# A change to a kernel

A Trainium2 kernel in raw Bass. Each change is traced through the code before it is run; then its result is given, and at the end why.

## The inputs

From the reference program:

~~~python
D_MODEL = 1024
BATCH = 1
SEQ = 128
DEPTH = 1
DEC_BATCH = 1
DEC_SEQ = 1024
PAST_LEN = 128
GRID_W = 64
POS_BASE = 10000.0
EPS = 1e-6
N_MOD = 6
N_DIR = 2
D_MIX = D_MODEL
D_ML = D_MIX // 2
N_ML_HEADS = 4
ML_HEAD = D_ML // N_ML_HEADS
ML_CHUNK = 64
N_GATE = N_DIR * 2 * N_ML_HEADS
D_RG = D_MIX - D_ML
N_RG_BLOCKS = 8
RG_BLOCK = D_RG // N_RG_BLOCKS
RG_C = 8.0
CONV_W = 4
CONV_PAD_LEFT = 2
D_IN = 4 * D_ML + N_GATE + 2 * D_RG
N_EXPERTS = 64
TOP_K = 8
N_GROUPS = 8
TOPK_GROUPS = 4
D_EXPERT = 256
D_SHARED = 256
ROUTED_SCALE = 2.5
MOE_BLOCK = 128
kernel_name = 'hybrid_mlstm_rglru_moe_diffusion_step'
~~~

The reference program's inputs, by name, type and shape:

~~~text
x_prompt: float32 [1, 128, 1024]
x_sample: float32 [1, 1024, 1024]
c: float32 [1, 1024]
state_mlstm_C: float32 [1, 1, 2, 4, 128, 128]
state_mlstm_n: float32 [1, 1, 2, 4, 128]
state_mlstm_m: float32 [1, 1, 2, 4]
state_rglru_h: float32 [1, 1, 2, 512]
c_ctx: float32 [1024]
w_ada: float32 [1, 1024, 6144]
b_ada: float32 [1, 6144]
norm1: float32 [1, 1024]
w_in: float32 [1, 1024, 3088]
mlstm_gate_bias: float32 [1, 2, 2, 4]
mlstm_norm: float32 [1, 512]
rg_conv_w: float32 [1, 4, 512]
rg_conv_b: float32 [1, 512]
rg_wa: float32 [1, 2, 8, 64, 64]
rg_ba: float32 [1, 2, 512]
rg_wx: float32 [1, 2, 8, 64, 64]
rg_bx: float32 [1, 2, 512]
rg_lambda: float32 [1, 2, 512]
rg_norm: float32 [1, 512]
w_out: float32 [1, 1024, 1024]
norm2: float32 [1, 1024]
router_w: float32 [1, 1024, 64]
router_bias: float32 [1, 64]
exp_w1: float32 [1, 64, 1024, 256]
exp_w3: float32 [1, 64, 1024, 256]
exp_w2: float32 [1, 64, 256, 1024]
shared_w1: float32 [1, 1024, 256]
shared_w3: float32 [1, 1024, 256]
shared_w2: float32 [1, 256, 1024]
norm_final: float32 [1024]
~~~

## The kernel

This version passes the check below. Parts that the changes do not touch are left out, as marked.

~~~python
from contextlib import ExitStack
import concourse.bass as bass
from concourse import mybir
F32 = mybir.dt.float32
BF16 = mybir.dt.bfloat16
F32R = mybir.dt.float32r
I32 = mybir.dt.int32
ALU = mybir.AluOpType
ACT = mybir.ActivationFunctionType
AX = mybir.AxisListType.X
P = 128
D = 1024
KT = D // P
NCTX, NLAT = 128, 1024
N = NCTX + NLAT
NT = N // P
SPANS = [(0, NCTX), (NCTX, 512), (NCTX + 512, 512)]
SEGS = [(0, NCTX), (NCTX, NLAT)]
# ... lines 19 to 25 left out
BIG = 1e30
NE, NGRP, DE = 64, 8, 256
# ... lines 28 to 43 stand in the diff
    c = np.zeros((P, C_END), np.float32)
    c[:, C_ID:C_ID + P] = np.eye(P)
    c[:, C_TRI:C_TRI + P] = p[:, None] < p[None, :]
    c[:, C_IOTA:C_IOTA + P] = p[None, :]
    c[:, C_NEGF:C_NEGF + P] = np.where(p[:, None] <= p[None, :], 0.0, -BIG)
    c[:, C_NEGB:C_NEGB + P] = np.where(p[:, None] >= p[None, :], 0.0, -BIG)
# ... lines 50 to 60 stand in the diff
    quarter = D // 4
    omega = (1.0 / (10000.0 ** (np.arange(quarter, dtype=np.float32) / np.float32(quarter)))).astype(np.float32)
    ra = np.arange(NLAT // 64, dtype=np.float32)[:, None] * omega
# ... lines 64 to 69 stand in the diff
        self.eng, self.sem, self.n = eng, sem, 0
    def __call__(self, ins):
        self.n += 1
        ins.then_inc(self.sem, 1)
        self.eng.wait_ge(self.sem, self.n)
def feat(ap):
# ... lines 76 to 82 stand in the diff
        (m.rgnc[:, :], feat(a["rg_norm"][0])),
        (m.convb[:, :], feat(a["rg_conv_b"][0])),
# ... lines 85 to 97 left out
class Ring:
    def __init__(self, eng, banks, done, free):
        self.eng, self.banks, self.done, self.free, self.n = eng, banks, done, free, 0
    def fill(self):
        if self.n >= len(self.banks):
            self.eng.wait_ge(self.free, self.n - len(self.banks) + 1)
        return self.banks[self.n % len(self.banks)]
    def filled(self, ins):
        ins.then_inc(self.done, 1)
        self.n += 1
    def drain(self):
        self.eng.wait_ge(self.done, self.n + 1)
        return self.banks[self.n % len(self.banks)]
    def drained(self, ins):
        ins.then_inc(self.free, 1)
        self.n += 1
# ... lines 114 to 123 left out
def stage_norm1(nc, a, m):
    with ExitStack() as ctx:
        sb = lambda name, shape, dt=F32: ctx.enter_context(nc.sbuf_tensor(name, shape, dt))
        sem = lambda name: ctx.enter_context(nc.semaphore(name))
# ... lines 128 to 155 left out
        full, free = sem("full1"), sem("free1")
        mod_row = sem("mod_row")
        dch = sem("dve_chain1")
# ... lines 159 to 248 left out
        def _(act):
# ... lines 250 to 269 left out
            for kind, t in seq:
# ... lines 271 to 287 left out
                else:
# ... lines 289 to 293 left out
                    for g in range(4):
                        ins = act.activation(m.g4[:, g, t * P:(t + 1) * P], bank[0:H, g * P:(g + 1) * P],
# ... lines 296 to 339 left out
def stage_rglru(nc, a, o, m):
    with ExitStack() as ctx:
        sb = lambda name, shape, dt=F32: ctx.enter_context(nc.sbuf_tensor(name, shape, dt))
        sem = lambda name: ctx.enter_context(nc.semaphore(name))
# ... lines 344 to 347 left out
        xc, tr, ti, aa, sq, hb = (sb(f"rg_{n}", [P, N]) for n in ("xc", "tr", "ti", "aa", "sq", "hb"))
        rows = sb("rows", [P, 2, N])
# ... lines 350 to 360 left out
        full, free = sem("full2"), sem("free2")
        dch, ach, pch = sem("dve_chain2"), sem("act_chain2"), sem("pool_chain2")
# ... lines 363 to 373 left out
        starts = [0, NCTX + 3]
        block = ctx.enter_context(nc.Block())
# ... lines 376 to 381 stand in the diff
                sp.dma_start(wg[g % NWG][:, :, :], w_in[:, :, groups[g]:groups[g] + 256]).then_inc(s_win[g % NWG], 16)
                if g == 0:
# ... lines 384 to 390 left out
            sp.dma_start(o[4][0, 0].rearrange("d h -> h d"), mfin[:, :], allow_slow_non_contiguous=True).then_inc(s_out, 16)
            sp.wait_ge(dir_done, 2 * RT)
# ... lines 393 to 398 stand in the diff
            pool.memset(xrp[:, :], 0.0).then_inc(zeroed, 1)
            pool.memset(rows[:, :, :], 0.0).then_inc(zeroed, 1)
# ... lines 401 to 457 left out
        def _(act):
# ... lines 459 to 463 left out
            def xr(i):
# ... lines 465 to 468 left out
                for t0, nt in SPANS:
                    bank = ring.drain()
                    s = 0 if t0 < NCTX else 1
                    at = starts[s] + 2 + (t0 - SEGS[s][0])
# ... lines 473 to 482 left out
            for i in range(RT):
                for d in range(2):
                    for k in range(2):
                        if k == 0 and (i or d):
                            act.wait_ge(dir_done, 2 * i + d)
                        for t0, nt in SPANS:
                            bank = ring.drain()
                            dst = (tr, ti)[k]
# ... lines 491 to 543 left out
        def _(dve):
# ... lines 545 to 562 left out
            def conv_tile(i):
                dve.wait_ge(free, NJ_TILE * i + 3 - (6 if i else 0) + (extra(i)))
                for s, (t0, nt) in enumerate(SEGS):
                    for j in range(4):
                        src = xrp[:, starts[s] + j:starts[s] + j + nt]
                        wj = m.convw[:, j, i:i + 1]
                        if j == 0:
                            ins = dve.tensor_scalar(xc[:, t0:t0 + nt], src, wj, m.convb[:, i:i + 1], ALU.mult, ALU.add)
# ... lines 571 to 665 left out
def stage_mlstm(nc, a, o, m):
    with ExitStack() as ctx:
        sb = lambda name, shape, dt=F32: ctx.enter_context(nc.sbuf_tensor(name, shape, dt))
        sem = lambda name: ctx.enter_context(nc.semaphore(name))
# ... lines 670 to 674 left out
        S = sb("S", [P, 2, 2, H, P + 1])
# ... lines 676 to 682 left out
        PS, PM, PX = m.banks[2], m.banks[3], m.banks[4:8]
        full, free = sem("full3"), sem("free3")
        dch = sem("dve_chain3")
# ... lines 686 to 699 left out
        U = len(units)
# ... lines 701 to 799 left out
        def _(act):
            ring = Ring(act, m.ring, full, free)
            for mt in range(2 * H):
                dst, scale = ((qT, 1.0), (kT, float(P) ** -0.5))[mt // H]
# ... lines 804 to 809 left out
            for n in range(-1, U + 1):
                fins = sum(u[2] for u in units[:max(n, 0)])
                if n + 1 < U:
# ... lines 813 to 819 left out
                    for h in range(H):
                        ins = act.activation(kw[:, h, :], bank[:, h * P:(h + 1) * P], ACT.Copy, scale=m.cols[:, j, 1, h:h + 1])
# ... lines 822 to 829 left out
                if n >= 1 and units[n - 1][2]:
                    c = units[n - 1][1]
                    bank = ring.drain()
                    for h in range(H):
                        ins = act.activation(m.yT[:, h, c * P:(c + 1) * P], bank[:, h * P:(h + 1) * P], ACT.Copy,
                                             scale=m.mlnc[:, h:h + 1])
                    ring.drained(ins)
                if 0 <= n < U and units[n][2]:
# ... lines 838 to 841 left out
                    for h in range(H):
                        ins = act.activation(sqs[:, :], hbuf[:, c, h, :], ACT.Square, accum_out=ss[:, h:h + 1])
# ... lines 844 to 846 left out
        def _(dve):
            link = Chain(dve, dch)
            fins = 0
            first = 3 * 2 * H + NT
            for n in range(-1, U + 1):
                if n + 1 < U:
# ... lines 853 to 857 left out
                    for h in range(H):
                        ins = dve.scalar_tensor_tensor(eb[(n + 1) % 2][:, h, :], PM[:, h * P:(h + 1) * P],
                                                       m.cols[:, j, 0, h:h + 1], m.neg[d], ALU.add, ALU.add)
                    ins.then_inc(logw, 1)
                if 0 <= n < U:
# ... lines 863 to 865 left out
                    for h in range(H):
                        ins = dve.tensor_scalar(nd[:, h, :], px(4 + h), m.cols[:, j, 2, h:h + 1], None, ALU.mult)
                    link(ins)
                    for h in range(H):
                        ins = dve.tensor_tensor(nd[:, h, :], nd[:, h, :], px(h), ALU.add)
                    link(ins)
                    for h in range(H):
                        st = S[:, seq, d, h, :]
                        ins = dve.scalar_tensor_tensor(st, st, m.decb[:, h, d, c:c + 1], px(8 + h), ALU.mult, ALU.add)
# ... lines 875 to 892 left out
                if 0 <= n < U and units[n][2]:
# ... lines 894 to 899 left out
                    hb = hbuf[:, c, :, :]
                    jobs = first + (min(n + 2, U)) + sum(u[2] for u in units[:n + 1]) + sum(u[2] for u in units[:max(n - 1, 0)])
                    dve.wait_ge(free, jobs)
                    link(dve.scalar_tensor_tensor(hb, ob[:, :, :], 1.0, hb, ALU.add, ALU.mult))
                    dve.tensor_tensor(hb, hb, rs[:, :].unsqueeze(2).to_broadcast([P, H, P]), ALU.mult).then_inc(y_ready, 1)
                    dve.wait_ge(y_ready, fins)
def stage_route(nc, a, m):
    with ExitStack() as ctx:
        sb = lambda name, shape, dt=F32: ctx.enter_context(nc.sbuf_tensor(name, shape, dt))
        sem = lambda name: ctx.enter_context(nc.semaphore(name))
# ... lines 910 to 919 left out
        sc, sbias, work, chosen = (sb(f"rt_{n}", [P, NE]) for n in ("sc", "sb", "work", "chosen"))
        ex = [sb(f"rt_ex{j}", [P, NE]) for j in range(2)]
        top = sb("rt_top", [P, NGRP, 8])
# ... lines 923 to 933 stand in the diff
        s_wo, s_in, s_x = sem("ld_wo"), sem("ld_route"), [sem(f"ld_x2_{j}") for j in range(2)]
# ... lines 935 to 940 left out
        def _(sp):
# ... lines 942 to 946 left out
            def store(t):
                rows = slice(t * P, (t + 1) * P)
                sp.wait_ge(x2_new, t + 1)
                sp.dma_start(m.x2[rows, :], x[t % 2][:, :]).then_inc(s_x2[t % 2], 16)
                sp.wait_ge(hn_new, t + 1)
                sp.dma_start(m.hn2[rows, :], hn[t % 2][:, :]).then_inc(s_hn[t % 2], 16)
# ... lines 953 to 955 left out
            for s in range(2):
                for dst, part in ((gate, 2), (shift, 3), (scale, 4)):
                    sp.dma_start(dst[s][:, :], m.mods[s:s + 1, part * D:(part + 1) * D].to_broadcast([P, D])).then_inc(s_in, 16)
                    n_in += 1
            sp.dma_start(n2row[:, :], a["norm2"].to_broadcast([P, D])).then_inc(s_in, 16)
            sp.dma_start(rw[:, :, :], a["router_w"][0].rearrange("(k p) n -> p k n", p=P)).then_inc(s_in, 16)
            sp.dma_start(rbias[:, :], a["router_bias"].to_broadcast([P, NE])).then_inc(s_in, 16)
# ... lines 963 to 972 left out
        def _(pool):
            pool.memset(zero[:, :], 0.0).then_inc(zero_set, 1)
            pool.wait_ge(zero_set, 1)
            pool.wait_ge(mixed, 2)
            for t in range(ROWS // P):
# ... lines 978 to 983 stand in the diff
            def mix(t):
# ... lines 985 to 1000 left out
            for t in range(NT):
# ... lines 1002 to 1011 left out
                pe.wait_ge(free, ring.n)
# ... lines 1013 to 1019 left out
            pe.wait_ge(picked, NT + 1)
# ... lines 1021 to 1027 stand in the diff
        def _(act):
# ... lines 1029 to 1035 stand in the diff
                    act.wait_ge(x2_sq, t)
                act.activation(sq[:, :], x[t % 2][:, :], ACT.Square, accum_out=ss[:, t:t + 1]).then_inc(x2_sq, 1)
                for half in range(2):
                    bank = ring.drain()
                    ring.drained(act.activation(hT[t % 2][:, 4 * half:4 * half + 4, :],
# ... lines 1041 to 1044 left out
                ring.drained(act.activation(ex[t % 2][:, :], bank[:, 0:NE], ACT.Exp, scale=-1.0))
                if t >= 1:
                    place_out(t - 1)
            place_out(NT - 1)
# ... lines 1049 to 1055 stand in the diff
            link(dve.tensor_copy(trib[:, :], m.tri))
            link(dve.tensor_copy(onesb[:, :], m.ones))
# ... lines 1058 to 1063 left out
            def residual(t):
# ... lines 1065 to 1067 left out
                if t >= 2:
                    dve.wait_ge(s_hn[t % 2], 16 * (t // 2))
                    dve.wait_ge(full, jobs(t - 2) + 2)
                h = hn[t % 2]
                for half in range(2):
                    c = slice(half * 512, (half + 1) * 512)
                    ins = dve.tensor_tensor(h[:, c], m.banks[2 + 2 * (t % 2) + half][:, :], gate[s][:, c], ALU.mult)
# ... lines 1075 to 1083 left out
            def jobs(t):
                return 3 * t + max(t - 1, 0)
            def pick(t):
                dve.wait_ge(free, jobs(t) + 3)
# ... lines 1088 to 1090 left out
                for g in range(NGRP):
                    ins = dve.max(top[:, g, :], sbias[:, g * 8:(g + 1) * 8])
# ... lines 1093 to 1104 left out
                mk = mask[:, t, :]
                link(dve.tensor_scalar(mk, chosen[:, :], BIG, None, ALU.is_equal))
# ... lines 1107 to 1127 stand in the diff
            link(dve.tensor_copy(nb[:, :], m.ones[:, 0:NE]))
            for j in range(1, NT):
                link(dve.scalar_tensor_tensor(nb[:, :], cnt[:, :], float(P * j), nb[:, :], ALU.is_gt, ALU.add))
            link(dve.tensor_tensor_scan(incl[:, :], m.ones[:, 0:NE], nb[:, :], 0.0, ALU.mult, ALU.add))
# ... lines 1132 to 1156 stand in the diff
        sem = lambda name: ctx.enter_context(nc.semaphore(name))
        w13 = sb("w13", [P, WSLOT, 2, KT, DE])
        w2 = sb("w2", [P, WSLOT, 2, D])
# ... lines 1160 to 1209 stand in the diff
                slot = e % WSLOT
                if r is not None:
# ... lines 1212 to 1219 left out
            def down_weights(e, r=None):
# ... lines 1221 to 1223 left out
                    p2 = wd[e]
                else:
# ... lines 1226 to 1237 stand in the diff
            def next_down(e, n, r=None):
                sp.wait_ge(down_done, ends(e - WSLOT, r))
                down_weights(e, r)
                sp.wait_ge(s_w2[e % WSLOT], 16 * n)
# ... lines 1242 to 1246 left out
            for e in range(WSLOT):
                sp.wait_ge(s_w[e], 32)
                sp.sem_inc(w_ready, 1)
# ... lines 1250 to 1265 left out
        @block.gpsimd
        def _(pool):
# ... lines 1268 to 1302 stand in the diff
            hold(gathered[0], n * 16 + 32)
# ... lines 1304 to 1316 stand in the diff
                    pe.wait_ge(xt_low, b)
                for k in range(KT):
                    mm = pe.transpose(b_turn[k // 4][:, (k % 4) * P:(k % 4 + 1) * P], xg[j][:, k:D:KT], m.ident)
# ... lines 1320 to 1327 stand in the diff
                    pe.wait_ge(h_done, b)
                (xh, xl), (wh, wl) = xT[j], wup[j]
# ... lines 1330 to 1333 left out
                mm.then_inc(up_done, 1)
            def turn_h(b, j):
                pe.wait_ge(h_done, b + 2)
                for i in range(2):
                    mm = pe.transpose(b_h[:, i * P:(i + 1) * P], hb[j][:, i:DE:2], m.ident)
                mm.then_inc(ht_out, 1)
            def down(b, j):
# ... lines 1341 to 1343 left out
                pe.wait_ge(ht_ready, b + 1)
                pe.wait_ge(y_act, b + 1)
                for half in range(2):
                    for i in range(2):
                        mm = pe.matmul(b_down[half][:, :], hT[:, i, :],
                                       w2[:, bass.ds(slot, 1), i, half * 512:(half + 1) * 512].rearrange("p s n -> p (s n)"),
                                       start=(i == 0), stop=(i == 1))
# ... lines 1351 to 1367 stand in the diff
        @block.scalar
        def _(act):
            def xt(b, j):
                act.wait_ge(turned, b + 1)
                if not (isinstance(b, int) and b < 2):
                    act.wait_ge(up_done, b - 1)
                act.activation(xT[j][0][:, 0:4, :], b_turn[0][:, :].rearrange("p (k n) -> p k n", k=4), ACT.Copy)
                act.activation(xT[j][0][:, 4:8, :], b_turn[1][:, :].rearrange("p (k n) -> p k n", k=4), ACT.Copy).then_inc(xt_ready, 1)
            def silu(b, j):
                act.wait_ge(up_done, b + 1)
                if not (isinstance(b, int) and b < 2):
                    act.wait_ge(h_done, b)
                act.activation(hs[j][:, :], b_up[j][:, 0:DE], ACT.Silu).then_inc(act_done, 1)
            def ht(b):
                act.wait_ge(ht_out, b + 2)
# ... lines 1383 to 1389 stand in the diff
                e = expert(act, b)
                act.wait_ge(w_ready, e + 1)
                if not (isinstance(b, int) and b < 2):
                    act.wait_ge(up_done, b - 1)
                for half in HALVES:
                    act.activation(part13(wup[j][0], half), raw13(e % WSLOT, half), ACT.Copy).then_inc(w_high, 1)
            n = pairs(act)
            act.sem_inc(y_act, 1)
# ... lines 1398 to 1402 left out
            with act.Fori(0, n) as r:
                for u in range(2):
                    ht(r * 2 + u)
                    high(r * 2 + (u + 2), u)
                    silu(r * 2 + (u + 1), 1 - u)
                    xt(r * 2 + (u + 2), u)
# ... lines 1409 to 1448 stand in the diff
                    dve.wait_ge(up_done, b - 1)
                for i in range(2):
# ... lines 1451 to 1495 stand in the diff
        sem = lambda name: ctx.enter_context(nc.semaphore(name))
        gate = [sb(f"gate6_{s}", [P, D]) for s in range(2)]
# ... lines 1498 to 1502 left out
        dch, x_new, x_sq, y_new = (sem(n) for n in ("dve_chain6", "x3_new", "x3_sq", "y_new"))
        block = ctx.enter_context(nc.Block())
        @block.sync
        def _(sp):
            for s in range(2):
                sp.dma_start(gate[s][:, :], m.mods[s:s + 1, 5 * D:6 * D].to_broadcast([P, D])).then_inc(s_in, 16)
            sp.dma_start(nfrow[:, :], a["norm_final"].unsqueeze(0).to_broadcast([P, D])).then_inc(s_in, 16)
            for t in range(NT):
# ... lines 1511 to 1513 left out
                sp.dma_start(y[t % 3][:, :], m.yacc[t * P:(t + 1) * P, :]).then_inc(s_x[t % 3], 16)
        @block.gpsimd
        def _(pool):
            for t in range(NT):
                pool.wait_ge(y_new, t + 1)
                dst = o[0][0] if t == 0 else o[1][0, (t - 1) * P:t * P, :]
                pool.dma_start(dst, x[t % 3][:, :]).then_inc(s_out[t % 3], 16)
# ... lines 1521 to 1552 left out
def program(nc, a, o):
    m = Bag()
    with ExitStack() as ctx:
        sb = lambda name, shape, dt=F32: ctx.enter_context(nc.sbuf_tensor(name, shape, dt))
        sem = lambda name: ctx.enter_context(nc.semaphore(name))
        dram = lambda name, shape: nc.dram_tensor(name, shape, F32, kind="Internal").ap()
        m.mods, m.x1, m.x2 = dram("mods_scratch", (2, 6 * D)), dram("x1_scratch", (N, D)), dram("x2_scratch", (N, D))
# ... lines 1560 to 1566 stand in the diff
        m.ones = m.cst[:, C_ONE:C_ONE + P]
        m.epsc = m.cst[:, C_EPS:C_EPS + 1]
        m.ld = sem("ld_small")
# ... lines 1570 to 1579 stand in the diff
            m.convw, m.h0c = sbm("convw", [P, 4, RT]), sbm("h0c", [P, 2, RT])
            m.lam, m.bgate = sbm("lam", [P, 2 * RT]), sbm("bgate", [P, 2, 2, RT])
# ... lines 1582 to 1593 left out
def kernel(**inputs):
    import numpy as np
    from concourse import bacc
    from concourse.bass_utils import run_bass_kernel_spmd
    nc = bacc.Bacc("TRN2", target_bir_lowering=False, num_devices=1)
    consts, pos_row, pos_col = shape_constants()
    data = {name: np.ascontiguousarray(inputs[name]) for name in INPUTS}
    data.update(consts=consts, pos_row=pos_row, pos_col=pos_col)
    arrays, a = {}, {}
    for name, x in data.items():
        arrays[f"in_{name}"] = x
        a[name] = nc.dram_tensor(f"in_{name}", x.shape, mybir.dt.from_np(x.dtype), kind="ExternalInput").ap()
    o = [nc.dram_tensor(f"out_{i}", s, F32, kind="ExternalOutput").ap() for i, s in enumerate(OUTPUTS)]
# ... lines 1607 to 1609 left out
~~~

## The check

Each version is built for the chip and then run in the instruction-level simulator with its race detector on. The run must end, and the outputs must be finite and agree with the reference within bounds. A version can fail by a data race, a semaphore race, a deadlock, NaN or inf, wrong values, a read of memory that it has not written, or a refusal by the build. The simulator fills memory that was never written with NaN and refuses most reads of bytes that still belong to an earlier tile. The race detector takes semaphore waits and drains, with what follows from them, as order. Queue order serves between TensorE's matmuls and transposes, except in the row-tile case below; on another engine it does not order a compute instruction's write after an earlier compute instruction's read, whatever the distance. It also counts as data races, when nothing orders them, two engines on one PSUM bank and 32-partition quadrant, reads included; two matmuls from different row tiles of one tiling mode into one bank and quadrant; and two Pool instructions in which different Q7 cores both read or both write the same 16 partitions, the cores being counted from each operand's start partition. A wait on an engine's compute instruction covers its earlier compute instructions. Most reads of SBUF or PSUM bytes last written under another tensor's name are refused, padding included.

## Change 1, to the kernel above

~~~diff
--- before.py
+++ after.py
@@ -28,16 +28,18 @@
 NX = NE + 1
 ROWS = N + P
 TABLE = 160
+NCOL = NT * (NX + 1)
 WSLOT = 3
 RS_MAGIC = 1597463007.0
 C_ID, C_TRI, C_IOTA, C_NEGF, C_NEGB = 0, P, 2 * P, 3 * P, 4 * P
 C_SEL = 5 * P
 C_ONE = C_SEL + H * P
-C_SLOT = C_ONE + P
-C_TOK = C_SLOT + 4
+C_TOK = C_ONE + P
 C_BLK = C_TOK + NT
 C_EPS = C_BLK + 2
-C_END = C_EPS + 1
+C_COL = C_EPS + 1
+C_TAB = C_COL + NE
+C_END = C_TAB + 2 * NCOL
 def shape_constants():
     import numpy as np
     p = np.arange(P, dtype=np.float32)
@@ -50,11 +52,9 @@
     for h in range(H):
         c[h, C_SEL + h * P:C_SEL + (h + 1) * P] = 1.0
     c[:, C_ONE:C_ONE + P] = 1.0
-    c[:, C_SLOT] = -p
-    c[:, C_SLOT + 1] = N + p
-    c[:, C_SLOT + 2] = p
     for t in range(NT):
-        c[:, C_TOK + t] = P * t - N
+        c[:, C_TOK + t] = P * t + p
+    c[:, C_COL:C_COL + NE] = NT * np.arange(NE, dtype=np.float32)[None, :] + 1.0
     c[:, C_BLK] = p
     c[:, C_EPS] = EPS
     c[:, C_BLK + 1] = P + p
@@ -64,6 +64,11 @@
     ca = np.arange(64, dtype=np.float32)[:, None] * omega
     row = np.concatenate([np.sin(ra), np.cos(ra)], -1).astype(np.float32)
     col = np.concatenate([np.sin(ca), np.cos(ca)], -1).astype(np.float32)
+    slots = c[:, C_TAB:C_END].view(np.int32).reshape(P, NCOL, 2)
+    slots[:, :, 0] = N + np.arange(P, dtype=np.int32)[:, None]
+    slots[:, NT * NE:NT * NX, 0] = np.arange(P, dtype=np.int32)[:, None] + P * np.arange(NT, dtype=np.int32)[None, :]
+    slots[:, NT * NE:NT * NX, 1] = np.ones(1, np.float32).view(np.int32)[0]
+    c[:, C_TAB:C_END] = slots.reshape(P, 2 * NCOL).view(np.float32)
     return c, row, col
 class Chain:
     def __init__(self, eng, sem):
@@ -76,7 +81,7 @@
     return ap.rearrange("(i p) -> p i", p=P)
 def small_loads(a, m):
     loads = [
-        (m.cst[:, :], a["consts"]),
+        (m.cst[:, :], a["consts"][:, 0:C_TAB]),
         (m.n1row[:, :], a["norm1"].to_broadcast([P, D])),
         (m.gbias[:, :], a["mlstm_gate_bias"][0].rearrange("d g h -> h (d g)")),
         (m.mlnc[:, :], feat(a["mlstm_norm"][0])),
@@ -376,6 +381,7 @@
         NJ_TILE = 3 + 12
         @block.sync
         def _(sp):
+            sp.dma_start(m.table, a["consts"][:, C_TAB:C_END].bitcast(I32).rearrange("p (c w) -> p c w", w=2)).then_inc(m.s_table, 16)
             for g in range(4):
                 if g >= NWG:
                     sp.wait_ge(win_used, g - NWG + 1)
@@ -393,6 +399,7 @@
             for d in range(2):
                 sp.dma_start(feat(o[5][0, 0, d]), fin[:, d, :], allow_slow_non_contiguous=True).then_inc(s_out, 16)
             sp.wait_ge(s_out, 48)
+            sp.wait_ge(m.s_table, 16)
         @block.gpsimd
         def _(pool):
             pool.memset(bd[:, :, :, :, :], 0.0).then_inc(zeroed, 1)
@@ -923,11 +930,20 @@
         gs, gr = sb("rt_gs", [P, 16]), sb("rt_gr", [P, 16])
         t8 = sb("rt_t8", [P, 8])
         mask = sb("mask", [P, NT, NE])
+        wts = [sb(f"wts{j}", [P, NE]) for j in range(2)]
+        rank = [sb(f"rank{j}", [P, NE]) for j in range(2)]
+        rank_i, row_i, col_i = (sb(f"{n}_i", [P, NE], I32) for n in ("rank", "row", "col"))
+        place, top_place = sb("place", [P, NE]), sb("top_place", [P, 8])
+        same = sb("same", [P, 8, NE])
+        at_slot = [sb(f"at_slot{j}", [P, 8], I32) for j in range(2)]
+        entries = [sb(f"entries{j}", [P, 8, 2], I32) for j in range(2)]
         maskb = [sb(f"maskb{j}", [P, NE], BF16) for j in range(2)]
         before = [sb(f"before{j}", [P, NE], BF16) for j in range(2)]
         trib, onesb = sb("trib", [P, P], BF16), sb("onesb", [P, P], BF16)
         nb, incl, cnt = sb("nb", [P, NE]), sb("incl", [P, NE]), sb("cnt", [P, NE])
-        blk, sh, zero = sb("blk", [P, 2]), sb("sh", [P, 1]), sb("zero", [P, D])
+        blk, first, zero = sb("blk", [P, 4]), sb("first", [P, 1]), sb("zero", [P, D])
+        s_entry, s_slots = [sem(f"st_entry{j}") for j in range(2)], sem("ld_slots")
+        slotted = sem("slotted")
         wsum = sb("wsum", [P, 1])
         full, free = sem("full4"), sem("free4")
         dch = sem("dve_chain4")
@@ -978,6 +994,16 @@
                 pool.dma_start(m.yacc[t * P:(t + 1) * P, :], zero[:, :]).then_inc(s_zero, 16)
             pool.dma_start(m.hn2[N:ROWS, :], zero[:, :]).then_inc(s_zero, 16)
             pool.wait_ge(s_zero, 16 * (ROWS // P + 1))
+            slot_rows = m.table.rearrange("p c w -> (p c) w")
+            for t in range(NT):
+                pool.wait_ge(slotted, t + 1)
+                for c in range(8):
+                    pool.indirect_dma_start(slot_rows, bass.IndirectOffsetOnAxis(ap=at_slot[t % 2][:, c:c + 1], axis=0),
+                                            entries[t % 2][:, c, :], None).then_inc(s_entry[t % 2], 16)
+            for j in range(2):
+                pool.wait_ge(s_entry[j], 128 * ((NT + 1 - j) // 2))
+            pool.dma_start(m.slots, m.table).then_inc(s_slots, 16)
+            pool.wait_ge(s_slots, 16)
         @block.tensor
         def _(pe):
             ring = Ring(pe, m.ring, full, free)
@@ -1021,7 +1047,7 @@
             ring.filled(pe.matmul(bank[:, 0:NE], onesb[:, :], before[NT % 2][:, :], start=True, stop=True))
             bank = ring.fill()
             pe.wait_ge(cnt_in, 1)
-            for j in range(2):
+            for j in range(4):
                 mm = pe.transpose(bank[0:1, j * P:(j + 1) * P], blk[:, j:j + 1], m.ident)
             ring.filled(mm)
         @block.scalar
@@ -1029,7 +1055,9 @@
             ring = Ring(act, m.ring, full, free)
             def place_out(t):
                 bank = ring.drain()
-                ring.drained(act.activation(m.dest[:, t, 0:NE], bank[:, 0:NE], ACT.Copy))
+                if t >= 2:
+                    act.wait_ge(slotted, t - 1)
+                ring.drained(act.activation(rank[t % 2][:, :], bank[:, 0:NE], ACT.Copy))
             for t in range(NT):
                 act.wait_ge(x2_new, t + 1)
                 if t >= 1:
@@ -1049,7 +1077,7 @@
             bank = ring.drain()
             ring.drained(act.activation(cnt[:, :], bank[:, 0:NE], ACT.Copy))
             bank = ring.drain()
-            ring.drained(act.activation(m.tab[:, 0:2 * P], bank[0:1, 0:2 * P], ACT.Copy))
+            ring.drained(act.activation(m.tab[:, 0:4 * P], bank[0:1, 0:4 * P], ACT.Copy))
         @block.vector
         def _(dve):
             link = Chain(dve, dch)
@@ -1107,21 +1135,36 @@
                 link(dve.tensor_tensor(sc[:, :], sc[:, :], mk, ALU.mult))
                 link(dve.reduce_sum(wsum[:, :], sc[:, :], AX))
                 link(dve.reciprocal(wsum[:, :], wsum[:, :]))
-                link(dve.tensor_scalar(sc[:, :], sc[:, :], wsum[:, :], 2.5, ALU.mult, ALU.mult))
-                for part in range(3):
-                    w = m.w3[:, t, 0:NE, part]
-                    link(dve.tensor_copy(w, sc[:, :]))
-                    if part < 2:
-                        link(dve.tensor_tensor(sc[:, :], sc[:, :], w, ALU.subtract))
+                link(dve.tensor_scalar(wts[t % 2][:, :], sc[:, :], wsum[:, :], 2.5, ALU.mult, ALU.mult))
                 if t >= 1:
                     dve.wait_ge(full, jobs(t) + 4)
                 link(dve.tensor_tensor(before[(t + 1) % 2][:, :], before[t % 2][:, :], mk, ALU.add))
                 dve.tensor_copy(maskb[t % 2][:, :], mk).then_inc(picked, 1)
+            def slots(t):
+                dve.wait_ge(free, jobs(t + 1) + 4 if t + 1 < NT else jobs(NT) + 1)
+                link(dve.tensor_copy(rank_i[:, :], rank[t % 2][:, :]))
+                link(dve.tensor_scalar(col_i[:, :], rank_i[:, :], 7, None, ALU.logical_shift_right))
+                link(dve.tensor_scalar(row_i[:, :], rank_i[:, :], P - 1, None, ALU.bitwise_and))
+                link(dve.tensor_tensor(place[:, :], col_i[:, :], m.cst[:, C_COL:C_COL + NE], ALU.add))
+                link(dve.scalar_tensor_tensor(place[:, :], row_i[:, :], float(NCOL), place[:, :], ALU.mult, ALU.add))
+                link(dve.tensor_tensor(place[:, :], place[:, :], mask[:, t, :], ALU.mult))
+                link(dve.max(top_place[:, :], place[:, :]))
+                if t >= 2:
+                    dve.wait_ge(s_entry[t % 2], 128 * (t // 2))
+                link(dve.tensor_scalar(at_slot[t % 2][:, :], top_place[:, :], -1.0, None, ALU.add))
+                link(dve.tensor_copy(entries[t % 2][:, :, 0], m.cst[:, C_TOK + t:C_TOK + t + 1].to_broadcast([P, 8])))
+                link(dve.tensor_tensor(same[:, :, :], place[:, :].unsqueeze(1).to_broadcast([P, 8, NE]),
+                                       top_place[:, :].unsqueeze(2).to_broadcast([P, 8, NE]), ALU.is_equal))
+                link(dve.tensor_tensor(same[:, :, :], same[:, :, :], wts[t % 2][:, :].unsqueeze(1).to_broadcast([P, 8, NE]), ALU.mult))
+                dve.reduce_sum(entries[t % 2][:, :, 1].bitcast(F32), same[:, :, :], AX).then_inc(slotted, 1)
+                dve.wait_ge(slotted, t + 1)
             residual(0)
             for t in range(NT):
                 if t + 1 < NT:
                     residual(t + 1)
                 pick(t)
+                if t >= 1:
+                    slots(t - 1)
             dve.tensor_copy(wsum[:, :], m.ones[:, 0:1]).then_inc(picked, 1)
             total = jobs(NT) + 1
             dve.wait_ge(free, total + 1)
@@ -1132,25 +1175,16 @@
             for j in range(2):
                 link(dve.tensor_scalar(work[:, :], incl[:, :], m.cst[:, C_BLK + j:C_BLK + j + 1], None, ALU.is_le))
                 link(dve.reduce_sum(blk[:, j:j + 1], work[:, :], AX))
+                link(dve.tensor_tensor(work[:, :], work[:, :], nb[:, :], ALU.mult))
+                link(dve.reduce_sum(first[:, :], work[:, :], AX))
+                link(dve.tensor_tensor(first[:, :], m.cst[:, C_BLK + j:C_BLK + j + 1], first[:, :], ALU.subtract))
+                link(dve.scalar_tensor_tensor(blk[:, 2 + j:3 + j], blk[:, j:j + 1], float(NT), first[:, :], ALU.mult, ALU.add))
             dve.tensor_copy(wsum[:, :], m.ones[:, 0:1]).then_inc(cnt_in, 1)
-            link(dve.tensor_tensor(nb[:, :], incl[:, :], nb[:, :], ALU.subtract))
-            link(dve.tensor_scalar(nb[:, :], nb[:, :], float(P), 1.0, ALU.mult, ALU.add))
-            ds = m.dest[:, :, 0:NE]
-            link(dve.tensor_tensor(ds, ds, nb[:, :].unsqueeze(1).to_broadcast([P, NT, NE]), ALU.add))
-            link(dve.tensor_tensor(ds, ds, mask[:, :, :], ALU.mult))
-            link(dve.tensor_scalar(ds, ds, -1.0, None, ALU.add))
-            link(dve.scalar_tensor_tensor(sh[:, :], incl[:, NE - 1:NE], float(P), m.cst[:, C_SLOT + 1:C_SLOT + 2], ALU.mult, ALU.add))
-            link(dve.tensor_scalar(m.dest[:, :, NE], m.cst[:, C_TOK:C_TOK + NT], sh[:, :], None, ALU.add))
-            link(dve.memset(m.w3[:, :, NE, :], 0.0))
-            link(dve.memset(m.w3[:, :, NE, 0:1], 1.0))
-            link(dve.tensor_copy(m.tab[:, 2 * P:2 * P + NE], incl[0:1, :]))
-            last = m.tab[:, 2 * P + NE:2 * P + NE + 1]
+            link(dve.tensor_copy(m.tab[:, 4 * P:4 * P + NE], incl[0:1, :]))
+            last = m.tab[:, 4 * P + NE:4 * P + NE + 1]
             link(dve.tensor_scalar(last, incl[0:1, NE - 1:NE], float(NT + 1), None, ALU.add))
             link(dve.tensor_scalar(last, last, 1, None, ALU.logical_shift_right))
-            for t in range(NT):
-                link(dve.tensor_copy(m.tok[:, t, 0:1], m.cst[:, C_SLOT + 2:C_SLOT + 3]))
-            link(dve.tensor_copy(m.tok[:, :, 1], m.cst[:, C_TOK:C_TOK + NT]))
-            link(dve.memset(m.tok[:, :, 2:3], 1.0))
+            slots(NT - 1)
 def stage_experts(nc, a, m):
     with ExitStack() as ctx:
         sb = lambda name, shape, dt=F32: ctx.enter_context(nc.sbuf_tensor(name, shape, dt))
@@ -1160,50 +1194,36 @@
         xg = [sb(f"xg{j}", [P, D]) for j in range(2)]
         xT = [[sb(f"xT{part}{j}", [P, KT, P], F32R) for part in "hl"] for j in range(2)]
         wup = [[sb(f"wup{part}{j}", [P, 2, KT, DE], F32R) for part in "hl"] for j in range(2)]
-        onehot = [sb(f"onehot{j}", [P, NT, P], BF16) for j in range(2)]
-        parts = [sb(f"parts{j}", [P, NT, 6], BF16) for j in range(2)]
-        base, dcol = sb("base", [P, 1]), sb("dcol", [P, NT])
-        fx = sb("fx", [P, 4])
-        idx_g, idx_s = [sb(f"idx_g{j}", [P, 1], I32) for j in range(2)], [sb(f"idx_s{j}", [P, 1], I32) for j in range(2)]
-        lst_new, lst = [sb(f"lst_new{j}", [P, 2]) for j in range(2)], [sb(f"lst{j}", [P, 2]) for j in range(2)]
+        idx_g, idx_s = [sb(f"idx_g{j}", [P, 1], I32) for j in range(2)], sb("idx_s", [P, 1], I32)
         hs, hb = [sb(f"hs{j}", [P, DE]) for j in range(2)], [sb(f"hb{j}", [P, DE]) for j in range(2)]
         hT = sb("hT5", [P, 2, P])
         y = [sb(f"y{j}", [P, D]) for j in range(2)]
-        b_list, b_turn, b_up, b_h, b_down = m.banks[0], m.banks[1:3], m.banks[3:5], m.banks[5], m.banks[6:8]
-        dch = sem("dve_chain5")
+        b_turn, b_up, b_h, b_down = m.banks[1:3], m.banks[3:5], m.banks[5], m.banks[6:8]
         s_w, s_w2 = [sem(f"ld_w{j}") for j in range(WSLOT)], [sem(f"ld_w2_{j}") for j in range(WSLOT)]
         w2_ready = sem("down_weights_in")
-        w_ready, marked, listed, fixed, turned, xt_ready, up_done, act_done, h_done = (sem(n) for n in (
-            "weights_in", "onehot_ready", "list_summed", "list_ready", "turned", "xT_ready", "up_done",
-            "silu_done", "h_ready"))
-        ht_out, ht_ready, down_done, y_act, scattered, scatter_done, copied, pool_step = (sem(n) for n in (
-            "h_turned", "hT_ready", "down_done", "y_copied", "scattered", "scatter_done", "list_kept", "pool_step"))
+        w_ready, listed, turned, xt_ready, up_done, act_done, h_done = (sem(n) for n in (
+            "weights_in", "list_copied", "turned", "xT_ready", "up_done", "silu_done", "h_ready"))
+        ht_out, ht_ready, down_done, y_act, scattered, scatter_done, pool_step = (sem(n) for n in (
+            "h_turned", "hT_ready", "down_done", "y_copied", "scattered", "scatter_done", "pool_step"))
         gathered = [sem(f"gathered{j}") for j in range(2)]
         w1 = a["exp_w1"][0].rearrange("e (p k) n -> e p k n", k=KT)
         w3 = a["exp_w3"][0].rearrange("e (p k) n -> e p k n", k=KT)
         wd = a["exp_w2"][0].rearrange("e (p j) n -> e p j n", j=2)
-        w_high, w_low1, w_low3, xt_low = (sem(n) for n in ("w_high", "w1_low", "w3_low", "xT_low"))
+        w_high, w_low, xt_low = (sem(n) for n in ("w_high", "w_low", "xT_low"))
         HALVES = [slice(0, 1), slice(1, 2)]
         block = ctx.enter_context(nc.Block())
         def entry(eng, i, hi, lo=0):
             return eng.value_load(m.tab[0:1, i], min_val=lo, max_val=hi)
         def pairs(eng):
-            return eng.value_load(m.tab[0:1, 2 * P + NE:2 * P + NE + 1], min_val=1, max_val=TABLE // 2)
+            return eng.value_load(m.tab[0:1, 4 * P + NE:4 * P + NE + 1], min_val=1, max_val=TABLE // 2)
         def raw13(slot, half):
             return w13[:, bass.ds(slot, 1), half, :, :].rearrange("p s w k n -> p (s w) (k n)")
         def part13(w, half):
             return w[:, half, :, :].rearrange("p w k n -> p w (k n)")
-        def low_part(eng, b, j, i, done):
-            e = expert(eng, b)
-            eng.wait_ge(w_ready, e + 1)
-            if not (isinstance(b, int) and b < 2):
-                eng.wait_ge(up_done, b - 1)
-            eng.wait_ge(w_high, 2 * b + (i + 1))
-            half = HALVES[i]
-            eng.tensor_tensor(part13(wup[j][1], half), raw13(e % WSLOT, half),
-                              part13(wup[j][0], half).bitcast(F32), ALU.subtract).then_inc(done, 1)
         def expert(eng, b):
             return entry(eng, bass.ds(b, 1), NE)
+        def column(eng, b):
+            return entry(eng, bass.ds(b + 2 * P, 1), NCOL - 1)
         @block.sync
         def _(sp):
             def up_weights(e, r=None):
@@ -1226,12 +1246,11 @@
                     p2 = a["shared_w2"][0].rearrange("(p j) n -> p j n", j=2)
                 sp.dma_start(w2[:, e % WSLOT, :, :], p2).then_inc(s_w2[e % WSLOT], 16)
             def ends(e, r=None):
-                at = 2 * P + e
+                at = 4 * P + e
                 return entry(sp, slice(at, at + 1) if r is None else bass.ds(r * WSLOT + at, 1), TABLE, 1)
             def next_up(e, n, r=None):
                 before = ends(e - WSLOT, r)
-                sp.wait_ge(w_low1, before)
-                sp.wait_ge(w_low3, before)
+                sp.wait_ge(w_low, 2 * before)
                 up_weights(e, r)
                 sp.wait_ge(s_w[e % WSLOT], 32 * n)
                 sp.sem_inc(w_ready, 1)
@@ -1268,35 +1287,35 @@
             def hold(s, value):
                 pool.wait_ge(s, value)
                 pool.sem_inc(pool_step, 1)
+            def tokens(b, dst, step):
+                c = column(pool, b)
+                pool.tensor_copy(dst[:, :], m.slots[:, bass.ds(c, 1), 0:1].rearrange("p c w -> p (c w)")).then_inc(listed, 1)
+                hold(listed, step)
             def gather(b, j, first=False):
-                hold(fixed, b + 1)
                 if not first:
+                    hold(gathered[j], (b // 2) * 16)
                     hold(turned, b - 1)
+                tokens(b, idx_g[j], b + 1 if isinstance(b, int) and b < 4 else 2 * b - 3)
                 pool.indirect_dma_start(xg[j][:, :], None, m.hn2, bass.IndirectOffsetOnAxis(ap=idx_g[j][:, :], axis=0)).then_inc(gathered[j], 16)
-            def low(b, j):
-                low_part(pool, b, j, 1, w_low3)
             def scatter(b, j):
                 if not (isinstance(b, int) and b == 0):
                     hold(scattered, b * 16)
                     pool.sem_inc(scatter_done, 1)
+                tokens(b, idx_s, 2 * b + 6)
                 hold(y_act, b + 2)
-                pool.indirect_dma_start(m.yacc, bass.IndirectOffsetOnAxis(ap=idx_s[j][:, :], axis=0), y[j][:, :], None,
+                pool.indirect_dma_start(m.yacc, bass.IndirectOffsetOnAxis(ap=idx_s[:, :], axis=0), y[j][:, :], None,
                                         compute_op=ALU.add).then_inc(scattered, 16)
             n = pairs(pool)
             pool.sem_inc(scatter_done, 2)
             gather(0, 0, True)
-            low(0, 0)
             gather(1, 1, True)
-            low(1, 1)
             gather(2, 0)
             gather(3, 1)
             for u in range(2):
-                low(u + 2, u)
                 gather(u + 4, u)
                 scatter(u, u)
             with pool.Fori(1, n) as r:
                 for u in range(2):
-                    low(r * 2 + (u + 2), u)
                     gather(r * 2 + (u + 4), u)
                     scatter(r * 2 + u, u)
             hold(scattered, n * 32)
@@ -1304,13 +1323,6 @@
             hold(gathered[1], n * 16 + 32)
         @block.tensor
         def _(pe):
-            def lists(b, j):
-                pe.wait_ge(marked, b + 1)
-                if not (isinstance(b, int) and b == 0):
-                    pe.wait_ge(fixed, b)
-                for t in range(NT):
-                    mm = pe.matmul(b_list[:, 0:6], onehot[j][:, t, :], parts[j][:, t, :], start=(t == 0), stop=(t == NT - 1))
-                mm.then_inc(listed, 1)
             def turn(b, j):
                 pe.wait_ge(gathered[j], (b // 2) * 16 + 16)
                 if not (isinstance(b, int) and b == 0):
@@ -1320,8 +1332,7 @@
                 mm.then_inc(turned, 1)
             def up(b, j):
                 pe.wait_ge(w_high, 2 * (b + 1))
-                pe.wait_ge(w_low1, b + 1)
-                pe.wait_ge(w_low3, b + 1)
+                pe.wait_ge(w_low, 2 * (b + 1))
                 pe.wait_ge(xt_ready, b + 1)
                 pe.wait_ge(xt_low, b + 1)
                 if not (isinstance(b, int) and b < 2):
@@ -1351,17 +1362,12 @@
                 mm.then_inc(down_done, 1)
             n = pairs(pe)
             pe.sem_inc(ht_out, 1)
-            lists(0, 0)
-            lists(1, 1)
-            lists(2, 0)
             turn(0, 0)
-            lists(3, 1)
             turn(1, 1)
             up(0, 0)
             with pe.Fori(0, n) as r:
                 for u in range(2):
                     turn_h(r * 2 + u, u)
-                    lists(r * 2 + (u + 4), u)
                     up(r * 2 + (u + 1), 1 - u)
                     turn(r * 2 + (u + 2), u)
                     down(r * 2 + u, u)
@@ -1383,7 +1389,7 @@
                 act.activation(hT[:, :, :], b_h[:, 0:DE].rearrange("p (i n) -> p i n", i=2), ACT.Copy).then_inc(ht_ready, 1)
             def y_half(b, j):
                 act.wait_ge(down_done, b + 1)
-                act.wait_ge(copied, b + 1)
+                act.wait_ge(scatter_done, b + 1)
                 act.activation(y[j][:, 0:512], b_down[0][:, :], ACT.Copy)
                 act.activation(y[j][:, 512:1024], b_down[1][:, :], ACT.Copy).then_inc(y_act, 1)
             def high(b, j):
@@ -1409,40 +1415,21 @@
                     y_half(r * 2 + u, u)
         @block.vector
         def _(dve):
-            BODY = 8
-            def mark(b, j, link):
-                e = bass.ds(expert(dve, b), 1)
-                if not (isinstance(b, int) and b == 0):
-                    dve.wait_ge(marked, b)
-                if not (isinstance(b, int) and b < 2):
-                    dve.wait_ge(listed, b - 1)
-                link(dve.tensor_scalar(dcol[:, :], m.dest[:, :, e].rearrange("p t e -> p (t e)"), base[:, :], None, ALU.subtract))
-                link(dve.tensor_scalar(base[:, :], base[:, :], float(P), None, ALU.add))
-                link(dve.tensor_copy(parts[j][:, :, 3:6], m.w3[:, :, e, :].rearrange("p t e w -> p (t e) w")))
-                dve.tensor_tensor(onehot[j][:, :, :], m.iota.unsqueeze(1).to_broadcast([P, NT, P]),
-                                  dcol[:, :].unsqueeze(2).to_broadcast([P, NT, P]), ALU.is_equal).then_inc(marked, 1)
-            def fix(b, j, link):
-                dve.wait_ge(listed, b + 1)
-                link(dve.tensor_copy(fx[:, 0:3], b_list[:, 0:3]))
-                link(dve.scalar_tensor_tensor(fx[:, 0:1], fx[:, 2:3], m.cst[:, C_SLOT:C_SLOT + 1], fx[:, 0:1], ALU.mult, ALU.add))
-                link(dve.scalar_tensor_tensor(lst_new[j][:, 0:1], fx[:, 1:2], m.cst[:, C_SLOT + 1:C_SLOT + 2], fx[:, 0:1], ALU.add, ALU.add))
-                link(dve.reduce_sum(lst_new[j][:, 1:2], b_list[:, 3:6], AX))
-                if not (isinstance(b, int) and b < 2):
-                    dve.wait_ge(gathered[j], (b // 2) * 16)
-                dve.tensor_copy(idx_g[j][:, :], lst_new[j][:, 0:1]).then_inc(fixed, 1)
-            def keep(b, j, link):
-                link(dve.tensor_copy(lst[j][:, :], lst_new[j][:, :]))
-            def rows(b, j):
-                dve.wait_ge(scatter_done, b + 1)
-                dve.tensor_copy(idx_s[j][:, :], lst[j][:, 0:1]).then_inc(copied, 1)
-                dve.wait_ge(copied, b + 1)
             def hidden(b, j):
                 dve.wait_ge(act_done, b + 1)
                 if not (isinstance(b, int) and b < 2):
                     dve.wait_ge(ht_out, b)
-                dve.scalar_tensor_tensor(hb[j][:, :], hs[j][:, :], lst[j][:, 1:2], b_up[j][:, DE:2 * DE], ALU.mult, ALU.mult).then_inc(h_done, 1)
+                weight = m.slots[:, bass.ds(column(dve, b), 1), 1:2].rearrange("p c w -> p (c w)").bitcast(F32)
+                dve.scalar_tensor_tensor(hb[j][:, :], hs[j][:, :], weight, b_up[j][:, DE:2 * DE], ALU.mult, ALU.mult).then_inc(h_done, 1)
             def low(b, j):
-                low_part(dve, b, j, 0, w_low1)
+                e = expert(dve, b)
+                dve.wait_ge(w_ready, e + 1)
+                if not (isinstance(b, int) and b < 2):
+                    dve.wait_ge(up_done, b - 1)
+                for i, half in enumerate(HALVES):
+                    dve.wait_ge(w_high, 2 * b + (i + 1))
+                    dve.tensor_tensor(part13(wup[j][1], half), raw13(e % WSLOT, half),
+                                      part13(wup[j][0], half).bitcast(F32), ALU.subtract).then_inc(w_low, 1)
             def x_low(b, j):
                 dve.wait_ge(xt_ready, b + 1)
                 if not (isinstance(b, int) and b < 2):
@@ -1451,45 +1438,18 @@
                     ins = dve.tensor_tensor(xT[j][1][:, 4 * i:4 * i + 4, :], b_turn[i][:, :].rearrange("p (k n) -> p k n", k=4),
                                             xT[j][0][:, 4 * i:4 * i + 4, :].bitcast(F32), ALU.subtract)
                 ins.then_inc(xt_low, 1)
-            link = Chain(dve, dch)
             dve.sem_inc(h_done, 1)
-            link(dve.memset(base[:, :], 0.0))
-            for j in range(2):
-                link(dve.tensor_copy(parts[j][:, :, 0:3], m.tok[:, :, :]))
-            mark(0, 0, link)
-            mark(1, 1, link)
-            for j in range(2):
-                fix(j, j, link)
-                keep(j, j, link)
-                mark(j + 2, j, link)
             low(0, 0)
             x_low(0, 0)
-            fix(2, 0, link)
-            mark(4, 0, link)
-            fix(3, 1, link)
             x_low(1, 1)
             low(1, 1)
             hidden(0, 0)
-            done = link.n
             n = pairs(dve)
             with dve.Fori(0, n) as r:
-                inner = LoopChain(dve, dch, done, r, 2 * BODY)
                 for u in range(2):
-                    rows(r * 2 + u, u)
-                    keep(r * 2 + (u + 2), u, inner)
-                    fix(r * 2 + (u + 4), u, inner)
                     low(r * 2 + (u + 2), u)
-                    mark(r * 2 + (u + 5), 1 - u, inner)
                     hidden(r * 2 + (u + 1), 1 - u)
                     x_low(r * 2 + (u + 2), u)
-                assert inner.n == 2 * BODY
-class LoopChain:
-    def __init__(self, eng, sem, before, it, per):
-        self.eng, self.sem, self.before, self.it, self.per, self.n = eng, sem, before, it, per, 0
-    def __call__(self, ins):
-        self.n += 1
-        ins.then_inc(self.sem, 1)
-        self.eng.wait_ge(self.sem, self.it * self.per + (self.before + self.n))
 def stage_final(nc, a, o, m):
     with ExitStack() as ctx:
         sb = lambda name, shape, dt=F32: ctx.enter_context(nc.sbuf_tensor(name, shape, dt))
@@ -1560,7 +1520,7 @@
         m.hn2, m.yacc = dram("hn2_scratch", (ROWS, D)), dram("yacc_scratch", (ROWS, D))
         m.banks = [ctx.enter_context(nc.psum_tensor(f"bank{j}", [P, 512], F32)) for j in range(8)]
         m.ring = m.banks[0:2]
-        m.cst = sb("cst", [P, C_END])
+        m.cst = sb("cst", [P, C_TAB])
         m.ident, m.tri, m.iota = m.cst[:, C_ID:C_ID + P], m.cst[:, C_TRI:C_TRI + P], m.cst[:, C_IOTA:C_IOTA + P]
         m.neg = [m.cst[:, C_NEGF:C_NEGF + P], m.cst[:, C_NEGB:C_NEGB + P]]
         m.sel = m.cst[0:H, C_SEL:C_SEL + H * P].rearrange("p (h t) -> p h t", h=H)
@@ -1570,10 +1530,10 @@
         m.modst = [sem(f"st_mod{j}") for j in range(2)]
         shared = sb("shared", [P, 2 * N])
         m.mn = shared[0:H, :].rearrange("p (d n) -> p d n", d=2)
-        nd_, nw = NT * NX, (NT * NX * 3 + 1) // 2
-        m.dest = shared[:, 0:nd_].rearrange("p (t e) -> p t e", t=NT)
-        m.w3 = shared[:, nd_:nd_ + nw].bitcast(BF16)[:, 0:NT * NX * 3].rearrange("p (t e w) -> p t e w", t=NT, e=NX)
-        m.tab, m.tok = sb("tab", [1, 2 * P + NE + 4], I32), sb("tok", [P, NT, 3], BF16)
+        m.slots = shared[:, 0:2 * NCOL].bitcast(I32).rearrange("p (c w) -> p c w", w=2)
+        m.table = nc.dram_tensor("slot_table", (P, NCOL, 2), I32, kind="Internal").ap()
+        m.s_table = sem("st_table")
+        m.tab = sb("tab", [1, 4 * P + NE + 4], I32)
         with ExitStack() as mixer:
             sbm = lambda name, shape, dt=F32: mixer.enter_context(nc.sbuf_tensor(name, shape, dt))
             m.mlnc, m.rgnc, m.convb = sbm("mlnc", [P, H]), sbm("rgnc", [P, RT]), sbm("convb", [P, RT])
~~~

### Trace

1. Hunks in order.
   - Constants: C_SLOT goes; C_COL, C_TAB and NCOL = 9·66 = 594 arrive. `shape_constants` builds an int32 slot image inside the float constants.
   - `small_loads` takes columns 0:C_TAB. The rglru SP queue copies the image to DRAM `slot_table` on `m.s_table`.
   - Route: new tiles wts, rank, place, same, at_slot and entries; semaphores s_entry, s_slots and slotted. Pool scatters entries. PE transposes four blk columns, ACT writes `rank` and tab[0:512], and DVE gains `slots(t)`.
   - Experts: lists, marks, fixes and LoopChain go. Pool copies indices, DVE reads weights in `m.slots`, and both low halves move to DVE on `w_low`.
   - Program: m.slots in `shared`, m.table, tab [1,580].

2. Image. `c[:, C_TAB:C_END].view(np.int32)` keeps the item size, and the result is assigned back, so view or copy makes no difference. Column c starts as token N+p, weight 0. Columns 576..584 hold p+128t with weight bits of 1.0. Columns 585..593 are padding. N+p ≤ 1279 < ROWS = 1280, so every index is in bounds. 2·NCOL = 1188 ≤ 2304 columns of `shared`.

3. Table load. SP issues it first in rglru and ends with `sp.wait_ge(m.s_table, 16)`. The scatters stand in a later Block, so the initial write has landed before them.

4. Place arithmetic. Rank r gives col = r>>7 and row = r&127; place = row·594 + 9e + 1 + col. The flattened table is `"p c w -> (p c) w"`, index p·594 + c, which equals place−1. For rank 300, e = 5: col 2, row 44, place 44·594+48 = 26184, slot 26183 = row 44, column 47 = 9·5+2. The largest value is below 76033 and exact in fp32. Shift and mask work int32 to int32; the mixed int/float adds use per-stream conversion. Masked entries are 0 and never equal a top value ≥ 1, so `same` picks exactly one weight for each of the eight.

5. `slots(t)` waits. jobs(1)=3, and place_out(0) is the fourth job of iteration 1, so free = 7 = jobs(1)+4. For t=4, place_out(4) makes free jobs(5)+4 = 23. For t=8, jobs(9)=27+8=35, so 36 = jobs(NT)+1. All agree. `rank[t%2]` is overwritten after `act.wait_ge(slotted, t - 1)`, which is slots(t−2) complete.

6. place_out(2) stands in ACT iteration 3 and needs slotted 1, produced in DVE iteration 1, whose waits reach no further than ACT iteration 2. At t=8 it needs slotted 7, from DVE iteration 7. No cycle.

7. wts reuse: pick(t) writes wts[t%2], then slots(t−1) reads the other; pick(t+1) writes that one after `dve.wait_ge(slotted, t + 1)`. Ordered.

8. Entry DMAs. Eight per t at 16 each. slots(2) waits 128 on s_entry[0], slots(8) waits 512. t=2's DMAs are issued only after slotted 3, itself behind that wait, so t=2 cannot fill t=0's count. Final waits: (9+1)//2 = 5, giving 640, and 9//2 = 4, giving 512. Both are the full counts, then the table read into `m.slots` and its own wait follow.

9. Are eight scatters in flight into one DRAM tensor a race? Within one DMA, ranks or experts differ between tokens, so slots are distinct; between DMAs likewise. The bytes are therefore disjoint by actual address. The Trainium skill warns about repeated indices and accumulates; these are plain, unique writes. Only a detector that charges the whole tensor to each indirect write would object, and that is not visible here.

10. Block tables. work = (incl ≤ b)·nb sums the blocks before the current expert, first = b − sum, column = 9e + first. nb is at least 1 and at most 9, fitting nine columns. Nothing in the loop writes nb, so it is intact for both j. Four transposes fill 512 fp32, one bank, and blk's four columns are linked before cnt_in. Totals are at most 64+72+9 = 145.

11. Look-ahead column. n = (T+10)>>1, so b reaches 2n+3 ≤ T+13, column ≤ 576+13 = 589 ≤ 593. The tail gives padding tokens with weight 0. `ends` and `pairs` move to 4P with the writer of `last`; 4P+NE+1 ≤ 580.

12. Pool `listed` counts: gathers 0..3 give 1..4; gather(4) 2·4−3 = 5, scatter(0) 6, gather(5) 7, scatter(1) 8, gather(6) 9, scatter(2) 10. Exact. idx_g[j] is rewritten after `hold(gathered[j], (b // 2) * 16)`: b=2 wants 16. The one idx_s is rewritten after scattered b·16. Final counts: 2n scatters give 32n; n+2 gathers each give 16n+32.

13. y buffers. scatter_done starts at 2, scatter(1) makes 3 after scatter(0) landed, and y_half(2) waits 3 before writing y[0]. scatter(2) makes 4 after scatter(1), which y_half(3) needs for y[1]. The removed `copied` guarded only index copies.

14. Low parts. DVE increments w_low twice per b. `up` waits 2(b+1). `next_up` waits 2·before, and each low followed w_high, so ACT's raw reads are covered too. up_done b−1 protects wup[j].

15. Order in the loop: DVE low(2) needs high(2), which ACT issues after ht(0); ht(0) needs turn_h(0), which needs hidden(0) from the prologue. hidden(1) needs silu(1), behind up(1), fed by prologue low(1) and x_low(1). Pool gather(4) needs turned 3, and PE turn(2) precedes down(0), so scatter(0) follows without a cycle. ACT's prologue lines 1398 to 1402 are left out, unchanged.

16. Operands. `weight` is a [P,1] fp32 view at a register-held column, used as pointer scalar. The Trainium skill allows a [P,1] scalar at its own dtype and does not say anything against a register-held start. The address is 4-byte aligned. Its bytes were written by the Pool DMA under `shared`, waited by s_slots. Pool's int32 copy carries values below 2^24 and touches no PSUM.

17. Space. Route grows by about 5 KiB; experts lose the onehots (4.6 KiB). Experts hold roughly 173 KiB of tiles plus about 17 KiB shared, cst and tab, below 208 KiB. The full route total cannot be formed.

18. Weighing: no certain fault was found. The riskiest new access is the burst of unordered scatters into `slot_table`, closed by distinct slots from `place` and by the 640/512 waits before the read-back. Second is the register-addressed pointer scalar in `hidden`. The forecast is a pass, with a data race or build refusal as the remaining doubts.

Verdict before the run: it passes the check (chance of passing: 77 in 100).

### Result

The version passed the check. It also gave the right result on a Trainium2 chip.

## Why change 1 passed

A near version failed with a data race:

~~~text
RaceCondition: Single-core race (core 0)
WRITE(idx_g0) without proper synchronization with prior op READ(idx_g0) that updates gathered0 to 16, but this WRITE only waited on gathered0 >= 0.
Prior Instruction I-6873 :  PL DMACopy out=[dt.float32@xg0_set:[[1024, 128], [1, 1024]]] in=[dt.float32@hn2_scratch_set:[[1024, 1280], [1, 1024]], dt.int32@idx_g0_set:[[1, 128], [1, 1]], R[Pool_last_index_6871]] queue=qPoolDynamic mode=Copy oob_is_err=True cce_op=AluOpType.bypass single_packet=False ant_dge_precooked=False  update:S[gathered0]+=16
[cut]
~~~

From that version to this one (the hunks that bear on the fault; 6 others are left out):

~~~diff
--- before.py
+++ after.py
@@ -1291,7 +1293,8 @@
                 hold(listed, step)
             def gather(b, j, first=False):
+                if not first:
+                    hold(gathered[j], (b // 2) * 16)
+                    hold(turned, b - 1)
                 tokens(b, idx_g[j], b + 1 if isinstance(b, int) and b < 4 else 2 * b - 3)
-                if not first:
-                    hold(turned, b - 1)
                 pool.indirect_dma_start(xg[j][:, :], None, m.hn2, bass.IndirectOffsetOnAxis(ap=idx_g[j][:, :], axis=0)).then_inc(gathered[j], 16)
             def scatter(b, j):
~~~

The place most easily broken is the reuse of the two gather index tiles. `tokens` makes Pool write `idx_g[j]`, and the indirect gather then reads it by DMA, which finishes later and outside Pool's order. Without a wait, `gather(2, 0)` would rewrite `idx_g[0]` while `gather(0, 0, True)` may still be reading it. `hold(gathered[j], (b // 2) * 16)` before `tokens` asks for 16 at b = 2 and 32 at b = 4, the full counts of the earlier gathers of that parity.

The near version ran `tokens` first, with only `hold(turned, b - 1)` after it. Its message names that pair's read: the gather into `xg0`, which "updates gathered0 to 16", against a WRITE(idx_g0) that "only waited on gathered0 >= 0". The writer's id is cut; it is likely the `tokens` copy of `gather(2, 0)`. The diff adds `hold(gathered[j], (b // 2) * 16)` ahead of the copy and moves `hold(turned, b - 1)` there too. `hold(turned, b - 1)` would probably cover it as well, since `turn` waits on `gathered[j]`; not run alone.

In the kernel before the change, `fix` held the same wait, `dve.wait_ge(gathered[j], (b // 2) * 16)`, ahead of its `idx_g` write. The rule is in the DMA skill page (the full completion count is the ordering), and the message applies it.

The trace in hindsight. Step 12 decided it: it quotes the `gathered` hold before the index rewrite and checks 16 at b = 2. Step 17 has a wrong number: "the onehots (4.6 KiB)" are 2·9·128·2 = 4608 bytes, 4.5 KiB. Its "about 5 KiB" of growth in the route stage is also high: the added tiles come to about 4.2 KiB. The verdict did not rest on either. Step 13 is wrong that the removed `copied` "guarded only index copies": `y_half` waited for `copied` at b + 1, which `rows` raised only after `scatter_done` reached b + 1, so it also guarded the rewrite of `y[j]`. The new direct wait on `scatter_done` keeps that guard. Step 15 leaned on ACT's left-out prologue lines. The pass settles, for the checker, step 9's doubt about eight scatters in flight into `slot_table`, and the doubt of step 18 about the register-addressed `weight`; the chip run gave right results with both.

To carry over. When an index tile's producer moves onto the engine that issues the indirect DMA, check that the rewrite waits for the earlier DMA's full semaphore count before the copy, not merely before the next DMA.
